# A change to a kernel

A Trainium2 kernel in raw Bass. Each change is traced through the code before it is run; then its result is given, and at the end why.

## The inputs

From the reference program:

~~~python
D_MODEL = 1024
BATCH = 1
SEQ = 1024
DEPTH = 1
DEC_BATCH = 8
DEC_SEQ = 8
PAST_LEN = 256
PAGE_SIZE = 128
N_MEM = 256
A_HEADS = 4
A_QK_DIM = 64
A_V_DIM = 128
A_WIDTH = A_HEADS * A_V_DIM
G_HEADS = 4
G_K_DIM = 64
G_V_DIM = 128
G_WIDTH = G_HEADS * G_V_DIM
G_GATE_RANK = 16
G_GATE_TAU = 16.0
M_HEADS = 4
M_DIM = 128
M_WIDTH = M_HEADS * M_DIM
BRANCH_WIDTH = 512
N_BRANCH = 3
Q_BLOCK = 128
GLA_CHUNK = 64
EPS = 1e-6
IN_SIZES = (A_HEADS * 2 * A_QK_DIM, A_HEADS * 2 * A_QK_DIM, A_WIDTH, A_WIDTH,
            G_HEADS * G_K_DIM, G_HEADS * G_K_DIM, G_WIDTH, G_WIDTH, G_GATE_RANK,
            M_WIDTH, M_WIDTH, N_BRANCH * D_MODEL)
IN_COLS = sum(IN_SIZES)
kernel_name = "hybrid_diffattn_gla_memory_decode_step"
_drawn_inputs = setup_inputs
def setup_inputs(seed: int = 0) -> dict:
    key = jax.random.key(seed)
    ks = jax.random.split(key, 32)
    f32 = jnp.float32
    n_pages = PAST_LEN // PAGE_SIZE
    used = DEC_BATCH * n_pages
    n_pool = used + max(1, used // 4)
    nrm = lambda k, shape, s: jax.random.normal(k, shape, f32) * s
    gain = lambda k, shape: 1.0 + 0.02 * jax.random.normal(k, shape, f32)
    page_table = jax.random.permutation(ks[0], n_pool)[:used].reshape(DEC_BATCH, n_pages).astype(jnp.int32)
    return {
        "x_prompt": nrm(ks[1], (BATCH, SEQ, D_MODEL), 1.0),
        "x_sample": nrm(ks[2], (DEC_BATCH, DEC_SEQ, D_MODEL), 1.0),
        "cache_k_a": nrm(ks[3], (DEPTH, n_pool, PAGE_SIZE, A_HEADS, 2 * A_QK_DIM), 1.0),
        "cache_v_a": nrm(ks[4], (DEPTH, n_pool, PAGE_SIZE, A_HEADS, A_V_DIM), 1.0),
        "page_table": page_table,
        "state_gla": nrm(ks[5], (DEPTH, DEC_BATCH, G_HEADS, G_K_DIM, G_V_DIM), 0.3),
        "cache_mem_k": nrm(ks[6], (DEPTH, DEC_BATCH, N_MEM, M_HEADS, M_DIM), 1.0),
        "cache_mem_v": nrm(ks[7], (DEPTH, DEC_BATCH, N_MEM, M_HEADS, M_DIM), 1.0),
        "mem_prompt": nrm(ks[8], (BATCH, N_MEM, D_MODEL), 1.0),
        "norm_x": gain(ks[9], (DEPTH, D_MODEL)),
        "w_in": nrm(ks[10], (DEPTH, D_MODEL, IN_COLS), D_MODEL ** -0.5),
        "g_qa": gain(ks[11], (DEPTH, A_QK_DIM)),
        "g_ka": gain(ks[12], (DEPTH, A_QK_DIM)),
        "lam": nrm(ks[13], (DEPTH, 4, A_QK_DIM), 0.1),
        "g_oa": gain(ks[14], (DEPTH, A_V_DIM)),
        "w_a2": nrm(ks[15], (DEPTH, G_GATE_RANK, G_HEADS * G_K_DIM), G_GATE_RANK ** -0.5),
        "b_a": nrm(ks[16], (DEPTH, G_HEADS * G_K_DIM), 0.1),
        "g_ob": gain(ks[17], (DEPTH, G_V_DIM)),
        "g_qm": gain(ks[18], (DEPTH, M_DIM)),
        "g_km": gain(ks[19], (DEPTH, M_DIM)),
        "norm_mem": gain(ks[20], (DEPTH, D_MODEL)),
        "w_mkv": nrm(ks[21], (DEPTH, D_MODEL, 2 * M_WIDTH), D_MODEL ** -0.5),
        "w_branch": nrm(ks[22], (DEPTH, N_BRANCH, BRANCH_WIDTH, D_MODEL), BRANCH_WIDTH ** -0.5),
        "w_o": nrm(ks[23], (DEPTH, D_MODEL, D_MODEL), D_MODEL ** -0.5),
    }
def setup_inputs(seed=0):
    import zlib
    import numpy as np
    out = dict(_drawn_inputs(seed))
    spreads = {}
    factors = {'g_qa': 8.0,
     'g_ka': 3.108,
     'lam': 8.0,
     'g_oa': 8.0,
     'g_ob': 8.0,
     'g_qm': 8.0,
     'g_km': 2.905,
     'norm_mem': 2.928}
    for name, (base, spread) in spreads.items():
        noise = np.random.default_rng([zlib.crc32(name.encode()), seed]).standard_normal(out[name].shape)
        drawn = base * np.exp(spread * noise) if base else spread * noise
        out[name] = __import__('jax').numpy.asarray(drawn.astype(out[name].dtype))
    for name, factor in factors.items():
        out[name] = (out[name] * factor).astype(out[name].dtype)
    return out
~~~

## The kernel

This version passes the check below. Parts that the changes do not touch are left out, as marked.

~~~python
import math
from contextlib import ExitStack
import numpy as np
import concourse.bass as bass
from concourse import mybir
F32 = mybir.dt.float32
F32R = mybir.dt.float32r
I32 = mybir.dt.int32
ALU = mybir.AluOpType
ACT = mybir.ActivationFunctionType
AX = mybir.AxisListType
P = 128
D = 1024
KD = D // P
NP_TOK, NS_TOK = 1024, 64
T = NP_TOK + NS_TOK
NMEM = 256
H = 4
W = 512
KW = W // P
NB = 8
QB = 8
# ... lines 23 to 29 left out
C_AQ, C_AK, C_AV, C_AZ = 0, 512, 1024, 1536
C_GQ, C_GK, C_GV, C_GZ, C_GR = 2048, 2304, 2560, 3072, 3584
C_MQ, C_MZ, C_GL = 3600, 4112, 4624
PT = NP_TOK // P
CH = [(0, 364), (364, 364), (728, 360)]
# ... lines 35 to 73 left out
    jobs, stage = [], {}
# ... lines 75 to 92 left out
JOBS, STAGE = heavy_jobs()
# ... lines 94 to 98 left out
    first, last = {}, {}
# ... lines 100 to 107 left out
        last[key] = n
    return [(key, last[key]) for key in first]
LOADS = ring_loads()
LOAD_OF = {key: i for i, (key, _) in enumerate(LOADS)}
# ... lines 112 to 141 left out
ROWS_TILE = lambda r: P if r < PT else NS_TOK
def parts_before(seq, n):
    return sum(1 for x in seq if x < n)
def hybrid_step(nc, x_prompt, x_sample, cache_k, cache_v, page_table, state_gla, mem_k, mem_v,
# ... lines 146 to 150 left out
    def sb(name, shape, dt=F32):
        return ctx.enter_context(nc.sbuf_tensor(name, shape, dt))
    def sem(name):
        return ctx.enter_context(nc.semaphore(name))
    xs = x_sample.rearrange("b q d -> (b q) d")
    NMT = NMEM // P
    TILES = [(mem_prompt[0, t * P:(t + 1) * P, :], P) for t in range(NMT)] + \
            [(x_prompt[0, t * P:(t + 1) * P, :], P) for t in range(PT)] + [(xs, NS_TOK)]
# ... lines 159 to 165 stand in the diff
            names = "abcd"[:len(shape)]
            return v.rearrange(f"p ({' '.join(names)}) -> p {' '.join(names)}",
                               **{c: s for c, s in zip(names, shape)})
        def at(off, shape):
            return shaped(arena[:, off:off + int(np.prod(shape))], shape)
        def part(name, off, shape):
            n = int(np.prod(shape))
            t = nc.alloc_sbuf_tensor_at(name, [P, n], F32R, offset=arena_base + 4 * off)
            return shaped(t[:, 0:n], shape)
        def pairs_of(name, places, width):
            return [part(f"{name}{i}_{x}", o + 2 * width * x, [2, width])
                    for i, (o, n) in enumerate(places) for x in range(n)]
        hT = at(0, [KD, T])
# ... lines 179 to 188 left out
        ring = [at(35072 + 2048 * i, [2048]) for i in range(2)]
        mkT, mv = at(39168, [H, NMEM]), at(39168 + 1024, [2, W])
        SCR = 41216
# ... lines 192 to 195 left out
        S = [at(SCR + 2048 * i, [2, NP_TOK]) for i in range(2)]
# ... lines 197 to 202 left out
        WIN = NS_TOK - QB + NS_TOK * H
# ... lines 204 to 209 left out
        lsig = at(GT, [2, T])
        gr = at(GT + 2176, [T])
        keep = at(GT + 3264, [T])
# ... lines 213 to 217 left out
        kdt = at(GT + 2816, [256])
        kdz = [at(GT + 3072 + 256 * i, [2, P]) for i in range(2)]
        att = at(GT + 3584, [H, P])
# ... lines 221 to 250 stand in the diff
        og = at(TAIL + 728 + 1024, [W])
        small = {k: sb("t_" + k, [P, tab[k].shape[1]]) for k in SMALL}
        ident, meanm = small["ident"], small["mean"]
        half_t, batch_t, comb_t = small["half"], small["batch"], small["comb"]
        gmask = small["gmask"][:, :].rearrange("p (l t) -> p l t", l=4)
        gx, gmem = sb("gx", [P, KD]), sb("gmem", [P, KD])
        gka_row, gkm_row = sb("gka_row", [P, 64]), sb("gkm_row", [P, P])
        ba_col = sb("ba_col", [P, 2])
        gcol = sb("gcol", [P, 4])
        GQA, GQM, GOA, GOB = range(4)
        eps = sb("eps", [P, 1])
# ... lines 262 to 273 left out
        hv_full = [sem("hv_full0"), sem("hv_full1")]
        hv_free = [sem("hv_free0"), sem("hv_free1")]
        ring_in = [sem("ring_in0"), sem("ring_in1")]
        tm_w = [sem(f"tm_w{i}") for i in range(7)]
        wo_in = sem("wo_in")
        first_in, consts_in = sem("first_in"), sem("consts_in")
        eps_ready, consts_ready = sem("eps_ready"), sem("consts_ready")
        x_loaded = [sem("x_loaded0"), sem("x_loaded1")]
        root_done, xn_done, xt_full, xt_done = (sem(k) for k in ("root_done", "xn_done", "xt_full", "xt_done"))
        sq_done, gsum_done, groot_done, nrm_done = (sem(k) for k in ("sq_done", "gsum_done", "groot_done", "nrm_done"))
        tr_full, tr_free = sem("tr_full"), sem("tr_free")
        rows_out = [sem("rows_out0"), sem("rows_out1")]
        out_done = sem("out_done")
        tanh_done = sem("tanh_done")
        dve_step, act_step = sem("dve_step"), sem("act_step")
        alibi_in, alibi_ready = sem("alibi_in"), sem("alibi_ready")
        sc_full, sc_read, nmx_ready, p_ready, a_ready = (sem(k) for k in ("sc_full", "sc_read", "nmx_ready", "p_ready", "a_ready"))
        pv_done = sem("pv_done")
        qpad_zero, qpad_ready, new_keys = sem("qpad_zero"), sem("qpad_ready"), sem("new_keys")
        tabs_in, pt_in = sem("tabs_in"), sem("pt_in")
        k_in, v_in = [sem("k_in0"), sem("k_in1")], [sem("v_in0"), sem("v_in1")]
        ktr_full, kts_copied = [sem("ktr_full0"), sem("ktr_full1")], [sem("kts_copied0"), sem("kts_copied1")]
        ss_full, ss_read = sem("ss_full"), sem("ss_read")
        gw_in, lg_full, lg_read, lsig_done, bb_ready = (sem(k) for k in ("gw_in", "lg_full", "lg_read", "lsig_done", "bb_ready"))
        gd_in, gd_exp, kd_ready, kdz_ready, u_full, st_ready = (sem(k) for k in ("gd_in", "gd_exp", "kd_ready", "kdz_ready", "u_full", "st_ready"))
        lv_in, lv_exp, lv_ready, at_full, masked, att_ready = (sem(k) for k in ("lv_in", "lv_exp", "lv_ready", "at_full", "masked", "att_ready"))
        st_in, st_out = [sem(f"st_in{i}") for i in range(3)], [sem(f"st_out{i}") for i in range(3)]
        vb_done, st_zero, bst_ready, bu_full = sem("vb_done"), sem("st_zero"), sem("bst_ready"), sem("bu_full")
        madd_done = sem("madd_done")
        m_full, m_max, m_exp, m_ready, om_full, mt_done = (sem(k) for k in ("m_full", "m_max", "m_exp", "m_ready", "om_full", "mt_done"))
        ats_zero, atsm_zero, otok_ready, os_full = sem("ats_zero"), sem("atsm_zero"), sem("otok_ready"), sem("os_full")
        qm_zero, qm_ready, ms_full = sem("qm_zero"), sem("qm_ready"), sem("ms_full")
# ... lines 306 to 311 stand in the diff
        o_full, o_free, osq_done, oroot_done, tail_done = (sem(k) for k in ("o_full", "o_free", "osq_done", "oroot_done", "tail_done"))
        def hv_wait_full(eng, n):
            eng.wait_ge(hv_full[n % 2], n // 2 + 1)
        def hv_wait_free(eng, n):
            eng.wait_ge(hv_free[n % 2], n // 2 + 1)
        def bc(ap, k):
            return ap.unsqueeze(2).to_broadcast([ap.shape[0], ap.shape[1], k])
        def norm_wait(eng, n):
            if JOBS[n][1] in ("k", "mk"):
                eng.wait_ge(nrm_done, KJ.index(n) + 1)
            else:
                hv_wait_free(eng, n)
        def nrm_of(n):
            return (nrmM if JOBS[n][1] == "mq" else nrm)[NJ.index(n) % 2]
        def tanh_reader(n):
            return n if JOBS[n][0] == "cols" else n + 1
        def slot_count(i):
# ... lines 329 to 335 stand in the diff
            x = NS_TOK - QB + NS_TOK * h - QB * b
            return buf[:, j, x:x + NS_TOK]
        def z_of(kind):
            return {"az": azT, "gz": gzT, "mz": mzT}[kind]
        def norm_dest(n):
            kind, r = JOBS[n][1], JOBS[n][2]
            dst = {"mk": mkT, "q": qT, "k": kT, "mq": mqT}[kind]
            rows = P if kind == "mk" else ROWS_TILE(r)
# ... lines 344 to 359 left out
        def _(pool):
            for n in STAGE["X"]:
                _, kind, r = JOBS[n]
# ... lines 363 to 368 left out
                elif kind in ("v", "mv"):
                    hv_wait_free(pool, n)
# ... lines 371 to 389 left out
            for x in range(2):
                pool.tensor_copy(kTsA[x][:, :, PAST:NSK], kT[:, :, NP_TOK:T]).then_inc(new_keys, 1)
# ... lines 392 to 395 left out
            pool.dma_start(gla_prompt[0, 0].rearrange("(k e) d v -> (e d) k v", e=2), St[(2 * PT) % 3])\
                .then_inc(st_out[(2 * PT) % 3], 16)
            for b in range(NB):
# ... lines 399 to 405 stand in the diff
            for h in range(H):
                if h:
                    pool.wait_ge(qm_ready, h)
                pool.tensor_copy(qpadM[:, h, :, 8 * h:8 * h + 8],
                                 mqT[:, h, NP_TOK:T].rearrange("p (b q) -> p b q", b=NB)).then_inc(qm_ready, 1)
            pool.wait_ge(qm_ready, H)
            for s in ("PB", "PM"):
                for n in STAGE[s]:
                    kind, br, f, c = JOBS[n]
                    if kind == "up":
                        x = 3 * KD * (br - 1) + 3 * f + c
                        c0, cw = CH[c]
                        hv_wait_free(pool, n)
                        if x:
                            pool.wait_ge(madd_done, x)
                        pool.tensor_tensor(out=merged[:, f, c0:c0 + cw], in0=merged[:, f, c0:c0 + cw],
                                           in1=tmp[x % 2][:, 0:cw], op=ALU.add).then_inc(madd_done, 1)
            for r in range(PT + 1):
                rows = ROWS_TILE(r)
                for j in range(2):
                    hv_wait_free(pool, STAGE["O"][2 * r + j])
                dst = y_prompt[0, r * P:(r + 1) * P, :] if r < PT else y_sample.rearrange("b q d -> (b q) d")
                pool.dma_start(dst, y_row[r % 2][0:rows, :]).then_inc(y_out[r % 2], 16)
        @block.sync
        def _(sp):
# ... lines 431 to 435 left out
            def load_slot(i):
                key, _ = LOADS[i]
                if i >= 2:
                    hv_wait_full(sp, LOADS[i - 2][1])
                slot, done = ring[i % 2], ring_in[i % 2]
                if key[0] == "pair":
                    _, br, f = key
                    c0 = C_GL + br * D + f * P
                    sp.dma_start(slot[:, 0:1024].rearrange("p (k n) -> p k n", k=KD),
                                 w_in[0, :, c0:c0 + P].rearrange("(k p) n -> p k n", p=P)).then_inc(done, 16)
                    sp.dma_start(slot[:, 1024:1536].rearrange("p (k n) -> p k n", k=KW),
                                 w_branch[0, br, :, f * P:(f + 1) * P].rearrange("(k p) n -> p k n", p=P))\
                        .then_inc(done, 16)
                else:
                    kind, f2 = key
                    c0 = {"az": C_AZ, "gq": C_GQ, "gk": C_GK, "gz": C_GZ, "gr": C_GR, "mz": C_MZ}[kind] + 256 * f2
                    wd = 16 if kind == "gr" else 256
                    sp.dma_start(slot[:, 0:KD * wd].rearrange("p (k n) -> p k n", k=KD),
                                 w_in[0, :, c0:c0 + wd].rearrange("(k p) n -> p k n", p=P)).then_inc(done, 16)
# ... lines 455 to 484 left out
            hv_wait_free(sp, STAGE["X"][-1])
# ... lines 486 to 492 left out
            sp.dma_start(new_t, tab["new"].rearrange("p (b t) -> p b t", b=NB)).then_inc(tabs_in, 16)
# ... lines 494 to 512 left out
            sp.wait_ge(pv_done, NU + NB)
            sp.dma_start(w_gv, w_in[0, :, C_GV:C_GV + W].rearrange("(k p) n -> p k n", p=P)).then_inc(tm_w[4], 16)
# ... lines 515 to 519 left out
            for b in range(NB):
# ... lines 521 to 523 left out
                else:
                    sp.wait_ge(st_out[x], 16 * (b // 3 + (x == 1)))
                sp.dma_start(St[x], state_gla[0, b].rearrange("(k e) d v -> (e d) k v", e=2))\
                    .then_inc(st_in[x], 16)
            MZ0 = LOAD_OF[("mz", 0)]
            load_slot(MZ0)
            load_slot(MZ0 + 1)
            for x in range(3):
                sp.wait_ge(st_out[x], 48)
# ... lines 533 to 557 stand in the diff
                if r >= 2:
                    hv_wait_free(sp, STAGE["O"][2 * (r - 2) + 1])
                src = x_prompt[0, r * P:(r + 1) * P, :] if r < PT else xs
                sp.dma_start(x_res[r % 2][0:ROWS_TILE(r), :], src).then_inc(xr_in[r % 2], 16)
            sp.wait_ge(y_out[0], 16 * ((PT + 2) // 2))
            sp.wait_ge(y_out[1], 16 * ((PT + 1) // 2))
            for x in range(3):
                sp.wait_ge(st_out[x], 48)
# ... lines 566 to 569 left out
        def _(pe):
# ... lines 571 to 573 left out
            def hv_begin(n):
                if n >= 2:
                    hv_wait_free(pe, n - 2)
# ... lines 577 to 582 left out
            def heavy(n):
# ... lines 584 to 586 left out
                if job[0] == "rows":
                    _, kind, r = job
                    i = {"mk": 0, "mv": 6, "q": 1, "k": 2, "v": 3, "gv": 4, "mq": 5}[kind]
                    pe.wait_ge(tm_w[i], 16)
                    rows = P if kind in ("mk", "mv") else ROWS_TILE(r)
                    if kind in ("mk", "mv"):
                        src, w = hT_mem, w_mem[:, :, W * (kind == "mv"):W * (kind == "mv") + W]
                    else:
                        src, w = hT, {1: wX[0], 2: wX[1], 3: wX[2], 4: w_gv, 5: w_mq}[i]
# ... lines 596 to 598 left out
                    for k in range(KD):
                        last = nc.tensor.matmul(bank[0:rows, :], src[:, k, r * P:r * P + rows],
                                                w[:, k, :], start=(k == 0), stop=(k == KD - 1))
# ... lines 602 to 608 stand in the diff
                        pe.wait_ge(mt_split, r - 1)
                        o = slice(j * W, (j + 1) * W)
                        last = split_product(bank[0:rows, :], [(m_hi[r % 2][:, k, 0:rows], m_lo[r % 2][:, k, 0:rows],
                                                                wo_hi[k // 2][:, k % 2, o], wo_lo[k // 2][:, k % 2, o]) for k in range(KD)])
# ... lines 613 to 619 stand in the diff
                    if job[0] == "cols":
                        i = LOAD_OF[(kind, f // 2)]
                        m = 16 if kind == "gr" else P
                        w = ring[i % 2][:, 0:KD * (16 if kind == "gr" else 256)].rearrange("p (k n) -> p k n", k=KD)
                        w = w[:, :, (f % 2) * P:(f % 2) * P + m]
                        src, kb, loads = hT, KD, 1 + i // 2
                    else:
                        i = LOAD_OF[("pair", kind, f)]
                        m = P
                        if job[0] == "gate":
                            w, src, kb = ring[i % 2][:, 0:1024].rearrange("p (k n) -> p k n", k=KD), hT, KD
                        else:
                            w = ring[i % 2][:, 1024:1536].rearrange("p (k n) -> p k n", k=KW)
# ... lines 633 to 644 stand in the diff
                        return
                    if job[0] == "up" and f == 0 and c == 0:
                        pe.wait_ge(*((tail_done, PT + 1), (tail_done, 2 * (PT + 1)), (mt_done, PT + 1))[kind])
                    for k in range(kb):
                        last = nc.tensor.matmul(bank[0:m, 0:cw], w[:, k, :], src[:, k, c0:c0 + cw],
# ... lines 650 to 662 left out
            def norm_transposes(n):
                _, rows = norm_dest(n)
# ... lines 665 to 679 left out
            def scores(u):
                i, h = u // H, u % H
                nk = (i + 1) * P
# ... lines 683 to 756 left out
            def tail_mean(k):
                n, _ = tail_of(k)
# ... lines 759 to 763 left out
            hv_wait_free(pe, STAGE["X"][-1])
# ... lines 765 to 805 left out
            for c, (c0, cw) in enumerate(CH):
                hv_wait_free(pe, STAGE["R"][c])
# ... lines 808 to 838 left out
            hv_wait_free(pe, STAGE["V"][-1])
# ... lines 840 to 902 left out
            def m_scores(i):
# ... lines 904 to 909 left out
                last.then_inc(m_full, 1)
# ... lines 911 to 936 left out
            def m_sample_scores(b):
                if b == 0:
                    pe.wait_ge(qm_ready, H)
# ... lines 940 to 959 left out
            pe.wait_ge(tr_free, TRN["norm", STAGE["Q"][-1]] + 1)
# ... lines 961 to 992 left out
        def _(act):
# ... lines 994 to 1000 left out
            def heavy(n):
                job = JOBS[n]
                bank = HV[n % 2]
                if job[0] == "rows":
                    _, kind, r = job
                    rows = P if kind in ("mk", "mv") else ROWS_TILE(r)
                    hv_wait_full(act, n)
                    if kind in NORMED:
                        m, g = NJ.index(n), W // NORMED[kind]
                        if m:
                            act.wait_ge(gsum_done, m)
                        nc.scalar.activation(sq[0:rows, :], bank[0:rows, :], ACT.Square).then_inc(sq_done, 1)
                        act.wait_ge(gsum_done, m + 1)
                        nc.scalar.activation(gstat[0:rows, 1, 0:g], gstat[0:rows, 0, 0:g], ACT.Sqrt,
                                             bias=eps[0:rows, :], scale=float(g) / W).then_inc(groot_done, 1)
                    else:
                        dst = {"v": vA, "mv": mv, "gv": gv}[kind][0:rows, r, :]
                        nc.scalar.copy(dst, bank[0:rows, :]).then_inc(hv_free[n % 2], 1)
                elif job[0] == "out":
                    return
                else:
                    _, kind, f, c = job
                    c0, cw = CH[c]
                    if job[0] == "up":
                        return
                    hv_wait_full(act, n)
                    if n in ZJ:
                        m = ZJ.index(n)
                        if m >= 2:
                            hv_wait_free(act, tanh_reader(ZJ[m - 2]))
                        out = nc.scalar.activation(tanh[m % 2][:, 0:cw], bank[:, 0:cw], ACT.Tanh, scale=0.5)
                        out.then_inc(hv_free[n % 2] if job[0] == "gate" else tanh_done, 1)
                    elif kind == "gr":
                        nc.scalar.copy(gr[0:16, c0:c0 + cw], bank[0:16, 0:cw]).then_inc(hv_free[n % 2], 1)
                    else:
                        dst, s = (gqT, 0.125) if kind == "gq" else (gkT, 1.0)
                        nc.scalar.mul(dst[:, f, c0:c0 + cw], bank[:, 0:cw], s).then_inc(hv_free[n % 2], 1)
            def row_stat(t):
# ... lines 1039 to 1044 left out
                nc.scalar.activation(rstat[0:n, 1:2], rstat[0:n, 0:1], ACT.Sqrt, bias=eps[0:n, :],
                                     scale=1.0 / D).then_inc(root_done, 1)
            def norm_evict(n):
# ... lines 1048 to 1051 left out
                if g is None:
                    nc.scalar.copy(dst, src).then_inc(tr_free, 1)
# ... lines 1054 to 1066 left out
            def tail_square(k):
                n, _ = tail_of(k)
# ... lines 1069 to 1072 left out
            def tail_root(k):
                n, _ = tail_of(k)
# ... lines 1075 to 1078 left out
            def exps(u):
                nk = (u // H + 1) * P
# ... lines 1081 to 1085 left out
            def weights_evict(u, g):
# ... lines 1087 to 1090 left out
                nc.scalar.copy(aT[u % 2][:, b0 * P:b1 * P], TR[:, 0:(b1 - b0) * P]).then_inc(tr_free, 1)
# ... lines 1092 to 1143 left out
            act.wait_ge(pv_done, NU + NB)
# ... lines 1145 to 1166 left out
            def decayed_evict(r):
# ... lines 1168 to 1171 left out
                nc.scalar.copy(kdt[0:n, :], TR[0:n, 0:256]).then_inc(tr_free, 1)
# ... lines 1173 to 1197 left out
            decayed_evict(PT)
            for n in jobs[1:]:
                heavy(n)
# ... lines 1201 to 1212 stand in the diff
                if i:
                    act.wait_ge(tr_full, TRN["m", i - 1, 1] + 1)
                b0 = 2 * (i % 2)
                for h in range(H):
                    last = nc.scalar.activation(Pm[:, h, :], sc_all[:, b0 + h // 2, NMEM * (h % 2):NMEM * (h % 2 + 1)],
                                                ACT.Exp, bias=nmx[:, h:h + 1], accum_out=psum_r[:, h:h + 1])
                last.then_inc(m_exp, 1)
            def m_evict(i, g):
                tr_wait("m", i, g)
                if i:
                    act.wait_ge(om_full, i)
                nc.scalar.copy(PmT[:, 4 * g:4 * g + 4, :], TR[:, :].rearrange("p (x t) -> p x t", x=4)).then_inc(tr_free, 1)
# ... lines 1225 to 1237 stand in the diff
                if b:
# ... lines 1239 to 1251 stand in the diff
                else:
                    act.wait_ge(atsm_zero, 1)
                for kb in range(2):
# ... lines 1255 to 1283 stand in the diff
                if r >= 4:
                    hv_wait_full(act, STAGE["O"][2 * (r - 2) + 1])
                    act.wait_ge(mt_split, r - 3)
                nc.scalar.copy(m_hi[r % 2][:, :, 0:n], merged[:, :, r * P:r * P + n]).then_inc(mt_high, 1)
        @block.vector
        def _(dve):
# ... lines 1290 to 1294 left out
            def heavy(n):
                job = JOBS[n]
                bank = HV[n % 2]
                if job[0] == "rows":
                    _, kind, r = job
# ... lines 1300 to 1316 left out
                    if n in KJ:
                        hv_wait_free(dve, n)
# ... lines 1319 to 1322 left out
                elif job[0] == "cols":
                    _, kind, f, c = job
                    if n not in ZJ:
                        return
                    c0, cw = CH[c]
                    m = ZJ.index(n)
                    dve.wait_ge(tanh_done, sum(1 for x in ZJ[:m + 1] if JOBS[x][0] == "cols"))
# ... lines 1330 to 1332 left out
                elif job[0] == "up":
                    _, br, f, c = job
                    c0, cw = CH[c]
                    hv_wait_full(dve, n)
                    hv_wait_free(dve, n - 1)
# ... lines 1338 to 1345 left out
                    nc.vector.scalar_tensor_tensor(out=out, in0=tanh[m % 2][:, 0:cw], scalar=1.0,
                                                   in1=bank[:, 0:cw], op0=ALU.add, op1=ALU.mult)                        .then_inc(hv_free[n % 2], 1)
                elif job[0] == "out":
                    _, r, j = job
                    rows = ROWS_TILE(r)
                    hv_wait_full(dve, n)
# ... lines 1352 to 1355 left out
                    nc.vector.tensor_tensor(out=y_row[r % 2][0:rows, j * W:(j + 1) * W], in0=bank[0:rows, :],
                                            in1=x_res[r % 2][0:rows, j * W:(j + 1) * W], op=ALU.add)                        .then_inc(hv_free[n % 2], 1)
# ... lines 1358 to 1396 left out
            def o_ready(k):
# ... lines 1398 to 1403 left out
                else:
                    dve.wait_ge(vb_done, NB)
            def tail_copy(k):
                n, _ = tail_of(k)
# ... lines 1408 to 1411 left out
            def sample_rows_copy(i, done, count):
                dve.wait_ge(done, count)
                nc.vector.tensor_copy((otok, otokM)[i][0:NS_TOK, :], OB[0:NS_TOK, :]).then_inc(otok_ready, 1)
            def tail_final(k, heads):
# ... lines 1416 to 1419 left out
                if h0 == 0:
                    dve.wait_ge(tr_free, TRN["mean", k] + 1)
                    if k <= PT:
                        c = min((k * P + n - 1) // CHW, 2)
                        for x in range(2):
                            hv_wait_free(dve, STAGE["A"][0] + KW * (c + 1) - 1 - x)
                    else:
                        hv_wait_free(dve, STAGE["Z"][-1])
# ... lines 1428 to 1434 left out
            def softmax_head(u):
                i, h = u // H, u % H
                nk = (i + 1) * P
# ... lines 1438 to 1450 left out
            def combine(u):
                nk = (u // H + 1) * P
# ... lines 1453 to 1490 left out
            hv_wait_full(dve, STAGE["X"][-1])
# ... lines 1492 to 1522 left out
            dve.wait_ge(pv_done, NU + NB)
# ... lines 1524 to 1542 left out
            def decay_start(r):
                n, L, b, _, _ = tile_views(r)
# ... lines 1545 to 1564 left out
            def level_operands(r, lc, L, ref, diag):
                n, _, b, q, kk = tile_views(r)
# ... lines 1567 to 1665 left out
            for b in range(NB):
# ... lines 1667 to 1670 left out
                state_step(St[(2 + b) % 3], St[(2 + b) % 3], b, 2 + b % 2, bst_ready)
                if b + 2 < NB:
                    split_keys(r, b % 2, 2 * PT + b + 2, batch_t[0:NS_TOK, b + 2:b + 3])
# ... lines 1674 to 1681 stand in the diff
                settle(nc.vector.reduce_max(mx[0:rows, 0:k], src, axis=AX.X))
                nc.vector.tensor_scalar(nmx[0:rows, 0:k], mx[0:rows, 0:k], -1.0, None, ALU.mult).then_inc(m_max, 1)
            def m_max_of(i):
                dve.wait_ge(m_full, i + 1)
                m_maxima(i, sc_all[:, 2 * (i % 2):2 * (i % 2) + 2, :].rearrange("p a n -> p (a n)")
                         .rearrange("p (h m) -> p h m", h=H), P, H)
            def m_weights(i):
                dve.wait_ge(m_exp, i + 1)
                settle(nc.vector.reciprocal(coef[:, :], psum_r[:, :]))
                for h in range(H):
                    last = nc.vector.tensor_scalar(Pm[:, h, :], Pm[:, h, :], coef[:, h:h + 1], None, ALU.mult)
                last.then_inc(m_ready, 1)
            def m_tail(k):
                n = ROWS_TILE(k)
# ... lines 1696 to 1700 left out
                nc.vector.scalar_tensor_tensor(out=z, in0=o_view(OB, n), scalar=0.25, in1=z, op0=ALU.mult,
                                               op1=ALU.mult).then_inc(mt_done, 1)
            m_max_of(0)
# ... lines 1704 to 1714 stand in the diff
                jobs = STAGE["PB"][3 * (PT + b):3 * (PT + b) + 3]
                dve.wait_ge(mtr_full[0], b + 1)
                if b:
# ... lines 1718 to 1762 stand in the diff
                    n = ROWS_TILE(r + 1)
                    dve.wait_ge(mt_high, r)
                    low(m_lo[(r + 1) % 2][:, :, 0:n], merged[:, :, (r + 1) * P:(r + 1) * P + n],
# ... lines 1766 to 1768 left out
_INS = ["x_prompt", "x_sample", "cache_k_a", "cache_v_a", "page_table", "state_gla", "cache_mem_k",
        "cache_mem_v", "mem_prompt", "norm_x", "w_in", "g_qa", "g_ka", "lam", "g_oa", "w_a2", "b_a",
        "g_ob", "g_qm", "g_km", "norm_mem", "w_mkv", "w_branch", "w_o"]
_OUTS = [(1, NP_TOK, D), (NB, QB, D), (1, 1, NP_TOK, H, P), (1, 1, NP_TOK, H, P),
         (1, NB, QB, H, P), (1, NB, QB, H, P), (1, 1, H, 64, P), (1, NB, H, 64, P),
# ... lines 1774 to 1782 left out
        args.append(nc.dram_tensor(name, a.shape, mybir.dt.from_np(a.dtype), kind="ExternalInput").ap())
# ... lines 1784 to 1792 left out
~~~

## The check

Each version is built for the chip and then run in the instruction-level simulator with its race detector on. The run must end, and the outputs must be finite and agree with the reference within bounds. A version can fail by a data race, a semaphore race, a deadlock, NaN or inf, wrong values, a read of memory that it has not written, or a refusal by the build. The simulator fills memory that was never written with NaN and refuses most reads of bytes that still belong to an earlier tile.

## Change 1, to the kernel above

~~~diff
--- before.py
+++ after.py
@@ -159,7 +159,7 @@
     NT = len(TILES)
     with ctx:
         arena_base = -(-nc.sbuf_base // 32) * 32
-        arena = sb("arena", [P, 51672])
+        arena = sb("arena", [P, 51928])
         def shaped(v, shape):
             if len(shape) == 1:
                 return v
@@ -221,30 +221,33 @@
         atm = at(8704 + 7 * T, [H, P])
         qe = at(GT + 4096, [2, 2, 2, P])
         St = [at(GT + 5120 + 256 * i, [2, P]) for i in range(3)]
-        Pm = at(SCR, [H, NMEM])
-        PmT = at(SCR + 1024, [8, P])
-        qpadM = at(SCR + 2048, [H, NB, 32])
-        w_mq = at(SCR + 4096, [KD, W])
-        kpageM = [at(SCR + 4096 + 1024 * i, [2, W]) for i in range(2)]
-        vpageM = [at(SCR + 6144 + 1024 * i, [2, W]) for i in range(2)]
-        kTsM = at(SCR + 3072, [H, NMEM])
-        PsM, aTsM = at(SCR, [NMEM]), at(SCR + 1024, [2, WIN])
-        otokM = at(39168, [W])
-        nrmM = [at(SCR + 512 * i, [W]) for i in range(2)]
-        h_hi = pairs_of("h_hi", [(22016, 2), (30720, 2)], T)
+        w_mq = at(SCR + 4352, [KD, W])
+        Pm = at(SCR + 4352, [H, NMEM])
+        PmT = at(SCR + 5376, [8, P])
+        qpadM = at(SCR + 6400, [H, NB, 32])
+        kpageM = [at(30720 + 1024 * i, [2, W]) for i in range(2)]
+        vpageM = [at(30720 + 2048 + 1024 * i, [2, W]) for i in range(2)]
+        PsM = at(30720 + 4096, [NMEM])
+        kTsM = at(SCR + 4352, [H, NMEM])
+        aTsM = at(SCR + 5376, [2, WIN])
+        TAIL = SCR + 8448
+        otokM = at(TAIL + 728, [W])
+        nrmM = [at(TAIL + 1240 + 512 * i, [W]) for i in range(2)]
+        h_hi = pairs_of("h_hi", [(22016, 2), (SCR, 2)], T)
         h_lo = pairs_of("h_lo", [(0, 4)], T)
         mz_hi, mz_lo = pairs_of("mz_hi", [(26368, 2)], T), pairs_of("mz_lo", [(17408, 2)], T)
-        wg_hi = [part(f"wg_hi{i}", 39168 + 1024 * i, [KD, P]) for i in range(2)]
+        wg_hi = [[part(f"wg_hi{i}_{x}", o + step * x, [KD // 2, P]) for x in range(2)]
+                 for i, (o, step) in enumerate(((35072 + 1536, 2048), (SCR + 7424, 512)))]
         wg_lo = [part(f"wg_lo{i}", 35072 + 2048 * i, [KD, P]) for i in range(2)]
         wu_lo = [part(f"wu_lo{i}", 35072 + 2048 * i + 1024, [KW, P]) for i in range(2)]
-        wu_hi = [part(f"wu_hi{i}", 35072 + 2048 * i + 1536, [KW, P]) for i in range(2)]
+        wu_hi = [part(f"wu_hi{i}", 39168 + 512 * i, [KW, P]) for i in range(2)]
         wo_hi, wo_lo = pairs_of("wo_hi", [(0, 4)], D), pairs_of("wo_lo", [(22016, 4)], D)
         m_hi = [part(f"m_hi{i}", 17408 + 1024 * i, [KD, P]) for i in range(2)]
         m_lo = [part(f"m_lo{i}", 17408 + 2048 + 1024 * i, [KD, P]) for i in range(2)]
-        w_out = at(SCR, [KD, D])
-        x_res = [at(30720 + 1024 * i, [D]) for i in range(2)]
-        y_row = [at(30720 + 2048 + 1024 * i, [D]) for i in range(2)]
-        TAIL = SCR + 8192
+        OUT_W = ((0, 4, 30720), (4, 3, SCR + 4352), (7, 1, 39168 + 1024))
+        w_out = [at(o + D * k, [D]) for _, n, o in OUT_W for k in range(n)]
+        x_res = [at(SCR + 1024 * i, [D]) for i in range(2)]
+        y_row = [at(SCR + 2048 + 1024 * i, [D]) for i in range(2)]
         tanh = [at(TAIL + CHW * i, [CHW]) for i in range(2)]
         sq = at(TAIL + 728, [W])
         rs_t = at(TAIL + 728 + 512, [W])
@@ -306,6 +309,7 @@
         km_in, vm_in = [sem("km_in0"), sem("km_in1")], [sem("vm_in0"), sem("vm_in1")]
         mtr_full, mts_copied = [sem("mtr_full0"), sem("mtr_full1")], [sem("mts_copied0"), sem("mts_copied1")]
         xr_in, y_out = [sem("xr_in0"), sem("xr_in1")], [sem("y_out0"), sem("y_out1")]
+        mz_split, h_high = sem("mz_split"), sem("h_high")
         mz_high, h_split, wh_high, w_split = (sem(k) for k in ("mz_high", "h_split", "wh_high", "w_split"))
         wo_high, wo_split, mt_high, mt_split = (sem(k) for k in ("wo_high", "wo_split", "mt_high", "mt_split"))
         lam_exp, lam_ready = sem("lam_exp"), sem("lam_ready")
@@ -329,7 +333,10 @@
             return 16 * sum(2 if LOADS[x][0][0] == "pair" else 1 for x in range(i % 2, i + 1, 2))
         def is_split(n):
             j = JOBS[n]
-            return (j[0] in ("gate", "up") and j[1] == 2 and j[2] >= 1) or (j[0] == "out" and j[1] >= 2)
+            return ((j[0] == "gate" and j[1] >= 1) or (j[0] == "up" and j[1] == 2 and j[2] >= 1)
+                    or (j[0] == "out" and j[1] >= 2))
+        def weights_number(br, f):
+            return KD * (br - 1) + f
         def batch_columns(buf, j):
             return buf[:, j, NS_TOK - QB:WIN].rearrange("p (h t) -> p h t", h=H)[:, :, 0:QB]
         def batch_window(buf, j, h, b):
@@ -399,7 +406,7 @@
                 pool.wait_ge(bst_ready, b + 1)
                 pool.dma_start(gla_sample[0, b].rearrange("(k e) d v -> (e d) k v", e=2), St[(2 + b) % 3])\
                     .then_inc(st_out[(2 + b) % 3], 16)
-            hv_wait_free(pool, STAGE["Q"][0])
+            hv_wait_full(pool, STAGE["Q"][-1])
             pool.memset(qpadM, 0.0).then_inc(qm_zero, 1)
             pool.wait_ge(qm_zero, 1)
             pool.wait_ge(tr_free, TRN["norm", STAGE["Q"][-1]] + 1)
@@ -533,25 +540,25 @@
             sp.dma_start(w_mq, w_in[0, :, C_MQ:C_MQ + W].rearrange("(k p) n -> p k n", p=P)).then_inc(tm_w[5], 16)
             load_slot(MZ0 + 2)
             load_slot(MZ0 + 3)
+            PB0 = LOAD_OF[("pair", 1, 0)]
+            for i in range(PB0, PB0 + 5):
+                load_slot(i)
+            sp.wait_ge(m_full, PT)
+            sp.wait_ge(qm_ready, H)
             for b in range(NB):
-                if b < 2:
-                    hv_wait_full(sp, STAGE["Q"][-1])
-                else:
+                if b >= 2:
                     sp.wait_ge(mtr_full[1], b - 1)
                 sp.dma_start(kpageM[b % 2], mem_k[0, b].rearrange("(g t) h d -> t g (h d)", g=2)).then_inc(km_in[b % 2], 16)
                 if b >= 2:
                     sp.wait_ge(om_full, PT + b - 1)
                 sp.dma_start(vpageM[b % 2], mem_v[0, b].rearrange("(g t) h d -> t g (h d)", g=2)).then_inc(vm_in[b % 2], 16)
-                if b == 1:
-                    for i in range(MZ0 + 4, MZ0 + 4 + 4):
-                        load_slot(i)
-                if b in (2, 3):
-                    load_slot(MZ0 + 6 + b)
-            load_slot(MZ0 + 10)
-            load_slot(MZ0 + 11)
+                if b in (1, 2, 4, 6):
+                    load_slot(PB0 + {1: 5, 2: 6, 4: 7, 6: 8}[b])
+            load_slot(PB0 + 9)
             sp.wait_ge(om_full, PT + NB)
-            sp.dma_start(w_out, w_o[0].rearrange("(k p) n -> p k n", p=P)).then_inc(wo_in, 16)
-            for i in range(MZ0 + 12, len(LOADS)):
+            for k0, nk, o in OUT_W:
+                sp.dma_start(at(o, [nk, D]), w_o[0, k0 * P:(k0 + nk) * P].rearrange("(k p) n -> p k n", p=P))                    .then_inc(wo_in, 16)
+            for i in range(PB0 + 10, len(LOADS)):
                 load_slot(i)
             hv_wait_full(sp, STAGE["PM"][-1])
             for r in range(PT + 1):
@@ -602,7 +609,7 @@
                 elif job[0] == "out":
                     _, r, j = job
                     rows = ROWS_TILE(r)
-                    pe.wait_ge(wo_in, 16)
+                    pe.wait_ge(wo_in, 16 * len(OUT_W))
                     pe.wait_ge(madd_done, 2 * 3 * KD)
                     if is_split(n):
                         pe.wait_ge(wo_split, KD)
@@ -613,7 +620,7 @@
                     else:
                         for k in range(KD):
                             last = nc.tensor.matmul(bank[0:rows, :], merged[:, k, r * P:r * P + rows],
-                                                    w_out[:, k, j * W:(j + 1) * W], start=(k == 0), stop=(k == KD - 1))
+                                                    w_out[k][:, j * W:(j + 1) * W], start=(k == 0), stop=(k == KD - 1))
                 else:
                     _, kind, f, c = job
                     c0, cw = CH[c]
@@ -633,12 +640,15 @@
                             src, kb = (azT, gzT, mzT)[kind], KW
                     pe.wait_ge(ring_in[i % 2], slot_count(i))
                     if is_split(n):
-                        pe.wait_ge(w_split, f)
-                        pe.wait_ge(h_split, c + 1)
                         t, gate = slice(c0, c0 + cw), job[0] == "gate"
-                        high, low = ((wg_hi, wg_lo) if gate else (wu_hi, wu_lo))
+                        pe.wait_ge(w_split, weights_number(kind, f) + 1)
+                        if gate:
+                            pe.wait_ge(h_split, (c0 + cw + P - 1) // P)
+                        else:
+                            pe.wait_ge(mz_split, c + 1)
                         last = split_product(bank[:, 0:cw], [
-                            (high[i % 2][:, k, :], low[i % 2][:, k, :],
+                            (wg_hi[f % 2][k // 4][:, k % 4, :] if gate else wu_hi[i % 2][:, k, :],
+                             (wg_lo if gate else wu_lo)[i % 2][:, k, :],
                              (h_hi if gate else mz_hi)[k // 2][:, k % 2, t],
                              (h_lo if gate else mz_lo)[k // 2][:, k % 2, t]) for k in range(kb)])
                         last.then_inc(hv_full[n % 2], 1)
@@ -1201,12 +1211,36 @@
             tail_square(2 * PT + 1)
             heavy(STAGE["MZ"][0])
             tail_root(2 * PT + 1)
-            for n in list(STAGE["MZ"])[1:]:
+            for k, n in enumerate(list(STAGE["MZ"])[1:]):
                 heavy(n)
+                if k < KD:
+                    if k == KD // 2:
+                        for x in range(3):
+                            act.wait_ge(st_out[x], 48)
+                    nc.scalar.copy(h_hi[k // 2][:, k % 2, :], hT[:, k, :]).then_inc(h_high, 1)
+            def high_weights(br, f):
+                i = LOAD_OF[("pair", br, f)]
+                slot = ring[i % 2]
+                act.wait_ge(ring_in[i % 2], slot_count(i))
+                if (br, f) == (1, 1):
+                    hv_wait_full(act, STAGE["Q"][-1])
+                for x in range(2):
+                    last = nc.scalar.copy(wg_hi[f % 2][x], slot[:, 512 * x:512 * (x + 1)]
+                                          .rearrange("p (k n) -> p k n", k=KD // 2))
+                if br == 2 and f:
+                    last = nc.scalar.copy(wu_hi[i % 2], slot[:, 1024:1536].rearrange("p (k n) -> p k n", k=KW))
+                last.then_inc(wh_high, 1)
+            def branch(n):
+                heavy(n)
+                kind, br, f, c = JOBS[n]
+                if kind == "up" and c == 0 and (br, f) != (2, KD - 1):
+                    high_weights(*((br, f + 1) if f + 1 < KD else (2, 0)))
             for n in STAGE["Q"]:
                 heavy(n)
                 if n - 1 in NJ:
                     norm_evict(n - 1)
+                if n == STAGE["Q"][2]:
+                    high_weights(1, 0)
             norm_evict(STAGE["Q"][-1])
             def m_exps(i):
                 act.wait_ge(m_max, i + 1)
@@ -1225,13 +1259,13 @@
             m_exps(0)
             for i in range(PT):
                 jobs = STAGE["PB"][3 * i:3 * i + 3]
-                heavy(jobs[0])
+                branch(jobs[0])
                 m_evict(i, 0)
-                heavy(jobs[1])
+                branch(jobs[1])
                 m_evict(i, 1)
                 if i + 1 < PT:
                     m_exps(i + 1)
-                heavy(jobs[2])
+                branch(jobs[2])
             for b in range(NB):
                 jobs = STAGE["PB"][3 * (PT + b):3 * (PT + b) + 3]
                 act.wait_ge(mtr_full[1], b + 1)
@@ -1239,13 +1273,13 @@
                     act.wait_ge(ms_full, b)
                 nc.scalar.copy(kTsM[:, :, P:2 * P], sc_all[:, 1, :].rearrange("p (h t) -> p h t", h=H))\
                     .then_inc(mts_copied[1], 1)
-                heavy(jobs[0])
+                branch(jobs[0])
                 act.wait_ge(m_max, PT + b + 1)
                 if b:
                     act.wait_ge(tr_full, TRN["ms", b - 1] + 1)
                 nc.scalar.activation(PsM[0:32, :], sc_all[0:32, 2, 0:NMEM], ACT.Exp, bias=nmx[0:32, 0:1],
                                      accum_out=psum_r[0:32, 0:1]).then_inc(m_exp, 1)
-                heavy(jobs[1])
+                branch(jobs[1])
                 tr_wait("ms", b)
                 if b:
                     act.wait_ge(om_full, PT + b)
@@ -1255,29 +1289,20 @@
                     last = nc.scalar.copy(batch_columns(aTsM, kb),
                                           TR[:, 32 * kb:32 * kb + 32].rearrange("p (h q) -> p h q", h=H))
                 last.then_inc(tr_free, 1)
-                nc.scalar.copy(h_hi[b // 2][:, b % 2, :], hT[:, b, :])
-                heavy(jobs[2])
-            def high_weights(f):
-                i = LOAD_OF[("pair", 2, f)]
-                slot = ring[i % 2]
-                act.wait_ge(ring_in[i % 2], slot_count(i))
-                nc.scalar.copy(wg_hi[i % 2], slot[:, 0:1024].rearrange("p (k n) -> p k n", k=KD))
-                nc.scalar.copy(wu_hi[i % 2], slot[:, 1024:1536].rearrange("p (k n) -> p k n", k=KW))                    .then_inc(wh_high, 1)
+                branch(jobs[2])
             for n in STAGE["PM"]:
                 kind, _, f, c = JOBS[n]
-                heavy(n)
+                branch(n)
                 if kind == "up" and f == 0:
                     hv_wait_full(act, n)
                     t = slice(CH[c][0], CH[c][0] + CH[c][1])
                     for x in range(KW // 2):
                         last = nc.scalar.copy(mz_hi[x][:, :, t], mzT[:, 2 * x:2 * x + 2, t])
                     last.then_inc(mz_high, 1)
-                if kind == "up" and c == 0 and f + 1 < KD:
-                    high_weights(f + 1)
             hv_wait_full(act, STAGE["PM"][-1])
-            act.wait_ge(wo_in, 16)
+            act.wait_ge(wo_in, 16 * len(OUT_W))
             for k in range(KD):
-                nc.scalar.copy(wo_hi[k // 2][:, k % 2, :], w_out[:, k, :]).then_inc(wo_high, 1)
+                nc.scalar.copy(wo_hi[k // 2][:, k % 2, :], w_out[k]).then_inc(wo_high, 1)
             act.wait_ge(madd_done, 2 * 3 * KD)
             for r in range(2, PT + 1):
                 n = ROWS_TILE(r)
@@ -1674,8 +1699,36 @@
             tail_copy(2 * PT + 1)
             heavy(STAGE["MZ"][0])
             tail_final(2 * PT + 1, (0, H))
-            for n in list(STAGE["MZ"])[1:] + list(STAGE["Q"]):
+            for n in list(STAGE["MZ"])[1:]:
                 heavy(n)
+            def low(out, whole, high):
+                return nc.vector.tensor_tensor(out=out, in0=whole, in1=high.bitcast(F32), op=ALU.subtract)
+            def low_weights(br, f):
+                i = LOAD_OF[("pair", br, f)]
+                slot = ring[i % 2]
+                dve.wait_ge(wh_high, weights_number(br, f) + 1)
+                for x in range(2):
+                    last = low(wg_lo[i % 2][:, 4 * x:4 * x + 4, :], slot[:, 512 * x:512 * (x + 1)]
+                               .rearrange("p (k n) -> p k n", k=KD // 2), wg_hi[f % 2][x])
+                if br == 2 and f:
+                    last = low(wu_lo[i % 2], slot[:, 1024:1536].rearrange("p (k n) -> p k n", k=KW), wu_hi[i % 2])
+                last.then_inc(w_split, 1)
+            def branch(n):
+                heavy(n)
+                kind, br, f, c = JOBS[n]
+                if kind == "up" and c == 0 and (br, f) != (2, KD - 1):
+                    low_weights(*((br, f + 1) if f + 1 < KD else (2, 0)))
+            dve.wait_ge(h_high, KD)
+            for r, n in enumerate(STAGE["Q"]):
+                heavy(n)
+                if r == PT:
+                    hv_wait_full(dve, n)
+                t = slice(r * P, r * P + ROWS_TILE(r))
+                for x in range(KD // 2):
+                    last = low(h_lo[x][:, :, t], hT[:, 2 * x:2 * x + 2, t], h_hi[x][:, :, t])
+                last.then_inc(h_split, 1)
+                if r == 2:
+                    low_weights(1, 0)
             def m_maxima(i, src, rows, k):
                 if i:
                     dve.wait_ge(m_exp, i)
@@ -1704,11 +1757,11 @@
             for i in range(PT):
                 jobs = STAGE["PB"][3 * i:3 * i + 3]
                 m_weights(i)
-                heavy(jobs[0])
+                branch(jobs[0])
                 if i + 1 < PT:
                     m_max_of(i + 1)
-                heavy(jobs[1])
-                heavy(jobs[2])
+                branch(jobs[1])
+                branch(jobs[2])
                 m_tail(i)
             nc.vector.memset(aTsM, 0.0).then_inc(atsm_zero, 1)
             for b in range(NB):
@@ -1718,45 +1771,32 @@
                     dve.wait_ge(ms_full, b)
                 nc.vector.tensor_copy(kTsM[:, :, 0:P], sc_all[:, 0, :].rearrange("p (h t) -> p h t", h=H))\
                     .then_inc(mts_copied[0], 1)
-                heavy(jobs[0])
+                branch(jobs[0])
                 dve.wait_ge(ms_full, b + 1)
                 m_maxima(PT + b, sc_all[0:32, 2, 0:NMEM], 32, 1)
                 dve.wait_ge(m_exp, PT + b + 1)
                 settle(nc.vector.reciprocal(coef[0:32, 0:1], psum_r[0:32, 0:1]))
                 nc.vector.tensor_scalar(PsM[0:32, :], PsM[0:32, :], coef[0:32, 0:1], None, ALU.mult).then_inc(m_ready, 1)
-                heavy(jobs[1])
-                heavy(jobs[2])
+                branch(jobs[1])
+                branch(jobs[2])
             sample_rows_copy(1, om_full, PT + NB)
             m_tail(PT)
-            def low(out, whole, high):
-                return nc.vector.tensor_tensor(out=out, in0=whole, in1=high.bitcast(F32), op=ALU.subtract)
-            def low_weights(f):
-                i = LOAD_OF[("pair", 2, f)]
-                slot = ring[i % 2]
-                dve.wait_ge(wh_high, f)
-                low(wg_lo[i % 2], slot[:, 0:1024].rearrange("p (k n) -> p k n", k=KD), wg_hi[i % 2])
-                last = low(wu_lo[i % 2], slot[:, 1024:1536].rearrange("p (k n) -> p k n", k=KW), wu_hi[i % 2])
-                last.then_inc(w_split, 1)
             for n in STAGE["PM"]:
                 kind, _, f, c = JOBS[n]
-                heavy(n)
+                branch(n)
                 if kind == "up" and f == 0:
                     t = slice(CH[c][0], CH[c][0] + CH[c][1])
-                    for x in range(KD // 2):
-                        low(h_lo[x][:, :, t], hT[:, 2 * x:2 * x + 2, t], h_hi[x][:, :, t])
                     dve.wait_ge(mz_high, c + 1)
                     for x in range(KW // 2):
                         last = low(mz_lo[x][:, :, t], mzT[:, 2 * x:2 * x + 2, t], mz_hi[x][:, :, t])
-                    last.then_inc(h_split, 1)
-                if kind == "up" and c == 0 and f + 1 < KD:
-                    low_weights(f + 1)
+                    last.then_inc(mz_split, 1)
             for k in range(KD // 2):
                 dve.wait_ge(wo_high, k + 1)
-                low(wo_lo[k // 2][:, k % 2, :], w_out[:, k, :], wo_hi[k // 2][:, k % 2, :]).then_inc(wo_split, 1)
+                low(wo_lo[k // 2][:, k % 2, :], w_out[k], wo_hi[k // 2][:, k % 2, :]).then_inc(wo_split, 1)
             heavy(STAGE["O"][0])
             for k in range(KD // 2, KD):
                 dve.wait_ge(wo_high, k + 1)
-                low(wo_lo[k // 2][:, k % 2, :], w_out[:, k, :], wo_hi[k // 2][:, k % 2, :]).then_inc(wo_split, 1)
+                low(wo_lo[k // 2][:, k % 2, :], w_out[k], wo_hi[k // 2][:, k % 2, :]).then_inc(wo_split, 1)
             heavy(STAGE["O"][1])
             for r in range(1, PT + 1):
                 if r < PT:
~~~

### Trace

1. Hunks in order.
- arena grows from 51672 to 51928 words.
- Layout, with SCR = 41216: w_mq, Pm and kTsM move to 45568; PmT and aTsM to 46592; qpadM to 47616; kpageM, vpageM, PsM to 30720..35072; TAIL to 49664; otokM and nrmM into TAIL; h_hi pairs 2,3 to SCR; wg_hi split in halves; wu_hi to 39168; w_out in three pieces; x_res, y_row to SCR.
- New semaphores mz_split, h_high; is_split covers branch-1 gates; weights_number.
- Pool: the qpadM memset waits for hv_full of the last Q job.
- SP: ring loads reordered, page loads gated by m_full and qm_ready, three w_o DMAs on wo_in.
- PE: wo_in 48, new w_split, h_split, mz_split counts.
- ACT: h_hi copies inside MZ, high_weights, branch.
- DVE: h_lo inside Q, low_weights, branch.

2. Space. CH[0] is 364 wide, so CHW is taken as 364. og ends at TAIL+728+1024+512 = 49664+2264 = 51928, the new arena size. nrmM[1] ends at TAIL+1240+1024 = 51928. Growth is 1 KiB per partition; the other tensors are left out, so no total can be formed.

3. Ring numbering. MZ0, MZ0+1 are mz. The old code loaded MZ0+2..MZ0+7, then `MZ0 + 6 + b` = MZ0+8, MZ0+9, then MZ0+10, MZ0+11. The new code loads MZ0+2, MZ0+3, then PB0... Without a duplicate or a gap PB0 must be MZ0+4, which would make MZ0+2, MZ0+3 something other than branch-1 pairs. The loop over PT+NB uses 48 PB jobs, 8 f × 6 jobs. PB0+8 is then pair (2,0). heavy_jobs and ring_loads are left out.

4. Does the constant agree? In old code PB jobs 0..23 (f 0..3) ran during the prompt tiles. If PB0 = MZ0+2, the old code had loaded f 0,1 before the pages and f 2..5 at b==1, all gated only by hv_full of f≤3; then MZ0+8, +9 = f 6, 7 at b 2, 3; MZ0+10 = (2,0), MZ0+11 = (2,1), needing f=7 done, after the batch loop. That fits. If PB0 = MZ0+4, the old MZ0+10 and MZ0+11 would be f 6, 7, loaded only after the b loop, whose b=7 step waits om_full PT+6, that is batch 5 finished; batch 4 runs jobs 36..38 of f=6. That would have deadlocked the passing code. W = 512 with 256 columns per slot also gives exactly two mz loads. So PB0 = MZ0+2 on the printed lines.

5. Consequence. New SP code: `load_slot(MZ0 + 2)`, `load_slot(MZ0 + 3)` stay as context, then `for i in range(PB0, PB0 + 5): load_slot(i)`. With PB0 = MZ0+2, pairs (1,0) and (1,1) are loaded twice. The alternative: are MZ0+2, MZ0+3 the loads for a stage "MZ" distinct from stage "Z"? STAGE["Z"] is waited in tail_final for k > PT, the gz tiles, so Z is gz, loaded earlier. LOAD_OF keys are (kind, f//2), f<4, so mz has two.

6. Retesting step 4 with PB0 = MZ0+4 against job order. If PE order in the old code places batch b's om_full before its jobs, vpage b=7 waits om_full PT+6, meaning PV of batch 5. On DVE, batch 5 follows heavy(jobs) of batch 4 in program order; on ACT, batch 4's `heavy(jobs[0])` is a gate of f=6 with hv_wait_full, before batch 5's exp. The deadlock would be certain, so step 4 stands. The new schedule's constants check the same way: at b=1 PB0+5 (f=5, used by batch 2), b=2 f=6 (batch 4), b=4 f=7, b=6 (2,0), then (2,1). These are coherent with PB0 as pair (1,0), and the old MZ0+10, +11 map to PB0+8, +9, and `range(MZ0 + 12` became `range(PB0 + 10`. That confirms PB0 = MZ0+2.

7. The second load_slot(PB0). It waits `hv_wait_full(sp, LOADS[MZ0][1])`, the last mz job, already met. So right after the first loads, SP issues the same two DMAs into ring[i%2][0:1024] and [1024:1536], again adding 32 to ring_in[i%2]. Nothing waits on the first copy's completion. The Trainium skill page "DMA: Bandwidth & Descriptors" states that two DMAs through one queue are not ordered and only the completion semaphore orders them. Two unordered writes to the same slot bytes result, on every schedule: SP issues load MZ0+2, then MZ0+3 (waiting the last mz job of slot 1), then PB0 again with no ring_in wait. The first copy was issued after mz f=1 finished and may have landed in time, but no wait makes that known to SP.

8. Semaphore side. `slot_count(i)` assumes 32 per pair. The wait in high_weights(1,0), at Q[2], can be met by increments of either copy. From f=2 on, the count is already reached by the duplicate, so ACT reads a slot while load PB0+2 is not even issued. That wait comes later than the duplicate DMA: the DMA is issued once hv_full of the last MZ job fires, before Q job 0 ends. The duplicate's increments arrive on ring_in while PE's earlier waits for mz have passed; the first ambiguous wait is at Q[2]. An increment check at issue could fire at the same instruction, yet two pair DMAs already share ring_in in the passing code.

9. Other places. h_hi[0,1] at 22016 is written during MZ with no new wait; its earlier owner is left out. h_hi[2,3] cover SCR..SCR+4352, guarded by st_out 48. h_lo overwrites hT tile r after heavy(n), whose wait on the bank is left out; r == PT waits explicitly. nrmM aliases rs_t and og in TAIL. wg_hi[1] at 48640..49664 lies in w_mq, closed by `hv_wait_full(act, STAGE["Q"][-1])`. qpadM 47616..48640 is closed likewise on Pool.

10. Counts. w_split: (1,0) gives 1, then one per f, so weights_number+1 matches, up to 16. h_split for c=0 is 491//128 = 3, c=1 855//128 = 6, c=2 1215//128 = 9 = PT+1. h_high needs 8 of 11 remaining MZ jobs, met. wg_lo rewrites the slot in place; gate (br,f) reads it after w_split.

11. w_out piece 7 at 40192 lies in mv, dead after the prompt tiles; piece 0..3 at 30720..34816 covers the pages, gated by om_full PT+NB; piece 4..6 at 45568..48640 stops before wg_hi[1].

12. Weighing. The duplicate load of pairs (1,0) and (1,1) follows from printed constants and occurs on every schedule. Its first effect is an unordered DMA write over ring bytes written by the earlier DMA, ahead of any ambiguous ring_in wait. The forecast is a data race on the ring slot, with a semaphore race on ring_in as the second candidate.

Verdict before the run: it fails with a data race (chance of passing: 6 in 100).

### Result

The version failed with a data race.

~~~text
RaceCondition: Single-core race (core 0)
WRITE(arena) without proper synchronization with prior op WRITE(arena) that updates ring_in1 to 208, but this WRITE only waited on ring_in1 >= 192. Both are SDMA packets (numbered per (queue, engine) ring, over the whole run, in the order their producers registered them): prior is packets on HWDGE queue of SP (qSPDynamicHW) engines 0,1,2,3,4,5,6,7,8,9,10,11,12,13,14,15 (#107 on engine 0); current is packets on HWDGE queue of SP (qSPDynamicHW) engines 0,1,2,3,4,5,6,7,8,9,10,11,12,13,14,15 (#111 on engine 0): same ring (engine 0), but no packet from #107 up to (not including) #111 carries DMB or [cut]
Prior Instruction I-731 :  SP DMACopy wait:S[hv_full0]>=67 out=[dt.float32@arena_set+37120:[[51928, 128], [128, 8], [1, 128]]] in=[dt.float32@w_in_set+5648:[[7696, 128], [985088, 8], [1, 128]]] queue=qSPDynamicHW mode=Copy oob_is_err=True cce_op=AluOpType.bypass single_packet=False ant_dge_precooked=True  update:S[ring_in1]+=16
Current Instruction I-737 :  SP DMACopy wait:S[hv_full0]>=67 out=[dt.float32@arena_set+37120:[[51928, 128], [128, 8], [1, 128]]] in=[dt.float32@w_in_set+5648:[[7696, 128], [985088, 8], [1, 128]]] queue=qSPDynamicHW mode=Copy oob_is_err=True cce_op=AluOpType.bypass single_packet=False ant_dge_precooked=True  update:S[ring_in1]+=16
~~~

## Trying a fix

Step 7 found it. Offset 37120 is `ring[1]`, and 5648 is `C_GL + 1024`, pair (1, 0): I-731 is `load_slot(MZ0 + 2)`, I-737 the loop's `load_slot(PB0)`. The message is cut after `DMB or`. Each pair needs one load, so the two stale calls should go.

~~~diff
--- before.py
+++ after.py
@@ -539,6 +539,4 @@
                 sp.wait_ge(st_out[x], 48)
             sp.dma_start(w_mq, w_in[0, :, C_MQ:C_MQ + W].rearrange("(k p) n -> p k n", p=P)).then_inc(tm_w[5], 16)
-            load_slot(MZ0 + 2)
-            load_slot(MZ0 + 3)
             PB0 = LOAD_OF[("pair", 1, 0)]
             for i in range(PB0, PB0 + 5):
~~~

Pairs (1, 0) and (1, 1) are loaded once, at the same place in SP order, so `slot_count` again matches 32 increments per pair. The later loads, `PB0 + 5` to `PB0 + 9`, each wait on jobs that earlier pages let finish, so no deadlock shows. The main risk is a hidden race in the new layout: `nrmM` over `rs_t` and `og`, the early `h_hi` copies, or `h_lo` over `hT`, where waits rest on left-out lines. Chance of passing: 77 in 100.

The patched version passed the check.

The run confirms that the cause was the repeated loads and that nothing else stops the simulator; the patched version was not run on a chip. Dropping the two calls cures the fault. Pairs (1, 0) and (1, 1) still load at that point of SP's order, and no part of the change is given up. The layout risks in the forecast rest on left-out lines, and the pass alone speaks for them.

## Why change 1 failed

The rule is in the code: a slot refill is ordered only by `hv_wait_full(sp, LOADS[i - 2][1])`, a job that PE runs after waiting on `ring_in` for load i-2. With each index loaded once, as in the passing kernel, that covers the slot's previous write. A repeat of the same i waits for the same job and so leaves its own first copy uncovered. The Trainium skill, "DMA: Bandwidth & Descriptors", agrees: a shared queue does not order two DMAs' writes.

The two copies carry identical bytes, but a chip would still be exposed (not run). Each `ring_in` runs 32 ahead of `slot_count`. The wait for pair (1, 2), 192+32+32 = 256, is met by the two copies of (1, 0), so `high_weights` can read the slot before its load lands.

The trace in hindsight. Steps 4 and 6 decided it by fixing PB0 = MZ0+2 from printed constants and an inferred job order, and step 7 named the racing writes.

Step 7 has two false phrases:
- "`LOADS[MZ0][1]`, the last mz job": it is the last job on the first mz load.
- "last mz job of slot 1": PB0 sits in `ring[1]`, so MZ0+3 waits on the load in `ring[0]`.

Step 8's "is not even issued" is too strong. The surplus lets the wait in `high_weights` pass without that load, but SP may already have issued it, since it waits only for the last job of pair (1, 0).

Steps 3 to 6 and step 10's 11 MZ jobs rested on left-out job lists.

The second fault, the surplus on `ring_in`, is gone in the patched version. Step 9's open doubts stand unchanged there and pass the simulator only.

To carry over. When a change renumbers ring loads from a new base (PB0 for MZ0), express both bases in one index and list every `load_slot` call, unchanged context lines included. Each index must be loaded exactly once, because both the refill wait and `slot_count` assume it.
